# A change to a kernel

A Trainium2 kernel in Tile for eight cores. Each change is traced through the code before it is run; then its result is given, and at the end why.

## The inputs

From the reference program:

~~~python
D_MODEL = 1024
BATCH = 1
SEQ = 512
DEPTH = 2
GRID_W = 64
CTX_LEN = 256
HEAD_DIM = 64
BRANCH_W = 256
N_BRANCH = 4
A_Q_HEADS = 4
A_KV_HEADS = 2
D_Q_HEADS = 4
D_KV_HEADS = 2
FNET_GROUPS = 4
SGU_GROUPS = 4
GROUP_W = 64
CHUNK = 128
Q_BLOCK = 128
WINDOW = 128
ROPE_BASE = 10000.0
EPS = 1e-6
KV_W = 128
IN_SIZES = (BRANCH_W, KV_W, KV_W, BRANCH_W,
            BRANCH_W, KV_W, KV_W, BRANCH_W,
            BRANCH_W, BRANCH_W,
            BRANCH_W, BRANCH_W, BRANCH_W)
IN_W = 9 * BRANCH_W + 4 * KV_W
kernel_name = "hybrid_prefix_dit_block"
_drawn_inputs = setup_float32
def setup_float32(seed: int = 0) -> dict:
    key = jax.random.key(0)
    ks = jax.random.split(key, 24)
    f32 = jnp.float32
    nrm = lambda k, shape, s: jax.random.normal(k, shape, f32) * s
    return {
        'x': nrm(ks[0], (BATCH, SEQ, D_MODEL), 1.0),
        'c': nrm(ks[1], (BATCH, D_MODEL), 1.0),
        'ctx': nrm(ks[2], (BATCH, CTX_LEN, D_MODEL), 1.0),
        'c_ctx': nrm(ks[3], (D_MODEL,), 1.0),
        'norm_w': 1.0 + nrm(ks[4], (DEPTH, D_MODEL), 0.02),
        'w_ada': nrm(ks[5], (DEPTH, D_MODEL, 3 * D_MODEL), 0.5 * D_MODEL ** -0.5),
        'b_ada': nrm(ks[6], (DEPTH, 3 * D_MODEL), 0.02),
        'w_in': nrm(ks[7], (DEPTH, D_MODEL, IN_W), D_MODEL ** -0.5),
        'qn_a': 1.0 + nrm(ks[8], (DEPTH, HEAD_DIM), 0.02),
        'kn_a': 1.0 + nrm(ks[9], (DEPTH, HEAD_DIM), 0.02),
        'qn_d': 1.0 + nrm(ks[10], (DEPTH, HEAD_DIM), 0.02),
        'kn_d': 1.0 + nrm(ks[11], (DEPTH, HEAD_DIM), 0.02),
        'sink_d': nrm(ks[12], (DEPTH, D_Q_HEADS), 0.5),
        'w_fnet': nrm(ks[13], (DEPTH, FNET_GROUPS, GROUP_W, GROUP_W), GROUP_W ** -0.5),
        'w_sp': nrm(ks[14], (DEPTH, SGU_GROUPS, CHUNK, CHUNK), CHUNK ** -0.5),
        'b_sp': 1.0 + nrm(ks[15], (DEPTH, SGU_GROUPS, CHUNK), 0.02),
        'w_br': nrm(ks[16], (DEPTH, N_BRANCH, BRANCH_W, D_MODEL), BRANCH_W ** -0.5),
        'w_merge': nrm(ks[17], (DEPTH, D_MODEL, N_BRANCH * D_MODEL), D_MODEL ** -0.5),
        'b_merge': nrm(ks[18], (DEPTH, N_BRANCH * D_MODEL), 0.02),
        'w_out': nrm(ks[19], (DEPTH, D_MODEL, D_MODEL), D_MODEL ** -0.5),
    }
def setup_float32(seed=0):
    import zlib
    import numpy as np
    out = dict(_drawn_inputs(seed))
    spreads = {}
    factors = {'ctx': 5.779,
     'norm_w': 8.0,
     'b_ada': 3.632,
     'qn_a': 8.0,
     'kn_a': 8.0,
     'qn_d': 8.0,
     'kn_d': 8.0,
     'sink_d': 8.0,
     'b_sp': 8.0,
     'b_merge': 8.0}
    for name, (base, spread) in spreads.items():
        noise = np.random.default_rng([zlib.crc32(name.encode()), seed]).standard_normal(out[name].shape)
        drawn = base * np.exp(spread * noise) if base else spread * noise
        out[name] = jnp.asarray(drawn.astype(out[name].dtype))
    for name, factor in factors.items():
        out[name] = (out[name] * factor).astype(out[name].dtype)
    return out
def setup_inputs():
    return {k: jnp.asarray(v).astype(jnp.bfloat16) for k, v in setup_float32(0).items()}
~~~

## The kernel

This version passes the check below. Parts that the changes do not touch are left out, as marked.

~~~python
import numpy as np
import ml_dtypes
import concourse.bass as bass
from concourse import mybir
from contextlib import ExitStack
BF = mybir.dt.bfloat16
F16 = mybir.dt.float16
F32 = mybir.dt.float32
ACT = mybir.ActivationFunctionType
ALU = mybir.AluOpType
AX = mybir.AxisListType
GROUPS = [list(range(8))]
# ... lines 13 to 22 left out
def _tables():
# ... lines 24 to 31 left out
    tok = np.arange(512)
    inv = 10000.0 ** (-np.arange(16, dtype=np.float64) / 16)
    ar = (tok // 64)[None, :] * inv[:, None]
    ac = (tok % 64)[None, :] * inv[:, None]
# ... lines 36 to 70 left out
def kernel(tc, ins, outs):
    with ExitStack() as es:
        es.enter_context(tc.manual_schedule())
        _body(tc, ins, outs, es)
def _body(tc, ins, outs, es):
    nc = tc.nc
    out = outs[0]
    mm = nc.tensor.matmul
    act = nc.scalar.activation
    V_ = nc.vector
# ... lines 81 to 83 left out
    P = es.enter_context(tc.sbuf_pool(name="persist", bufs=1))
    W = es.enter_context(tc.sbuf_pool(name="work", bufs=1))
# ... lines 86 to 88 left out
    def ld(dst, src, eng=None):
        i = (eng or nc.sync).dma_start(out=dst, in_=src)
        if gate[0] is not None:
            tc.add_manual_dep(i.ins, gate[0].ins.name, SYNC, reason="load behind an exchange")
        return i
    def load(name, shape, dt, src, eng=None):
        t = P.tile(shape, dt, name=name)
        ld(t[:], src, eng)
        return t
    def psbig():
        return big.tile([128, 1024], F32, name="bigt")
    def pssm():
        return smp.tile([128, 512], F32, name="smt")
    def psga():
        return ga.tile([128, 512], F32, name="gat")
    owed = {}
    def bcast(cc, i, o, a, **kw):
        inc = owed.pop(i, 0) + cc.remote_dma_broadcast_einops(o, a, remote_sem=cc.sems[i], **kw)
        return lambda *aps: cc.wait_inc(cc.sems[i], inc, acquire=list(aps))
    def bcast_more(cc, i, o, a, **kw):
        owed[i] = owed.get(i, 0) + cc.remote_dma_broadcast_einops(o, a, remote_sem=cc.sems[i], **kw)
    crow = P.tile([16, 128], BF, name="crow")
    ld(crow[0:8, :], ins["c"][0].rearrange("(k p) -> k p", p=128), nc.scalar)
    ld(crow[8:16, :], ins["c_ctx"][:].rearrange("(k p) -> k p", p=128), nc.gpsimd)
    vecs = P.tile([22, 128], BF, name="vecs")
    ld(vecs[0:6, :], ins["b_ada"][:, :].rearrange("l (j p) -> (l j) p", p=128), nc.scalar)
    ld(vecs[6:22, :], ins["norm_w"][:, :].rearrange("l (j p) -> (l j) p", p=128), nc.scalar)
# ... lines 116 to 118 left out
    def load_wada(l, n):
        t = P.tile([128, 8, 384], BF, name="wada")
        v = ins["w_ada"][l].rearrange("(k p) f -> p k f", p=128)
        s = 8 // n
        for h in range(n):
            ld(t[:, s * h:s * h + s, :], v[:, s * h:s * h + s, :])
        wada[l] = t
    load_wada(0, 2)
    xtm = P.tile([128, 6, 1024], BF, name="xtm")
    for m in range(4):
        ld(xtm[:, m, :], ins["x"][0, 128 * m:128 * m + 128, :], nc.gpsimd if m % 2 else nc.sync)
# ... lines 130 to 134 left out
    def load_win(l, lo, hi):
        if win[l] is None:
            if l == 0:
                win[l] = P.tile([128, 8, 448], BF, name="win0")
            else:
                win[l] = P.tile([128, 6, 1024], BF, name="xtm")[:].rearrange("p m c -> p (m c)")[:, 0:3584].rearrange("p (k f) -> p k f", k=8)
        v = ins["w_in"][l].rearrange("(k p) f -> p k f", p=128)
# ... lines 142 to 153 left out
        for dst, off, n in parts[lo:hi]:
            ld(win[l][:, :, dst:dst + n], v[:, :, bass.ds(off, n)])
    load_win(0, 0, 2)
    eps = P.tile([128, 1], F32, name="eps")
    V_.memset(eps[:], 1e-6)
# ... lines 159 to 164 left out
    blk = P.tile([128, 128], BF, name="blk")
    V_.memset(blk[:], 0.0)
    V_.memset(blk[0:64, 0:64], 1.0 / 64)
    V_.memset(blk[64:128, 64:128], 1.0 / 64)
    eye_h = P.tile([128, 128], F16, name="eye_h")
    modt = [P.tile([128, 24, 2], F32, name=f"mod{l}") for l in range(2)]
# ... lines 171 to 173 left out
    def send_hx(cc, i, h, half):
        s = slice(4 * half, 4 * half + 4)
        bcast(cc, i, Hx[:, s].rearrange("p k (r t) -> p k r t", r=8), h[:, s, :], repeat="R p k t -> S p k R t")(Hx[:, s])
    def send_hc(cc, i, h):
        bcast(cc, i, Hc[:].rearrange("p k (r t) -> p k r t", r=8), h[:], repeat="R p k t -> S p k R t")(Hc[:])
    PARTS = ((64, 0), (32, 1))
    cca = tc.collective(replica_groups=GROUPS, shared_outs=[modt[0][:]], sems=1, stream="a")
    cc = cca.__enter__()
    pc = pssm()
    mm(pc[:, 0:16], lhsT=crow[:], rhs=eye_b[0:16, 0:16], start=True, stop=True)
    th = W.tile([128, 16], F32, name="th")
    V_.tensor_scalar(out=th[:], in0=pc[:, 0:16], scalar1=-1.0, scalar2=80.0, op0=ALU.mult, op1=ALU.min)
    act(out=th[:], in_=th[:], func=ACT.Exp)
    V_.tensor_scalar(out=th[:], in0=th[:], scalar1=1.0, scalar2=None, op0=ALU.add)
# ... lines 188 to 190 left out
    pw = psga()
    for _ in range(8):
        mm(pw[:], lhsT=warm[:, 0:128], rhs=warm[:], start=True, stop=True)
    pv_ = pssm()
# ... lines 195 to 197 left out
    def keep_warm(n):
        pw = psga()
        for _ in range(n):
            mm(pw[:], lhsT=warm[:, 0:128], rhs=warm[:], start=True, stop=True)
    acol = [None, None]
    def mod_own(l):
        pm = psga()
        for k in range(8):
            for j in range(3):
                mm(pm[:, 2 * j:2 * j + 2], lhsT=wada[l][:, k, 128 * j:128 * j + 128], rhs=scT[:, k::8],
                   start=(k == 0 and j == 0), stop=(k == 7), skip_group_check=True)
        mine = W.tile([128, 3, 2], F32, name="modmine")
        i = V_.tensor_add(mine[:], pm[:, 0:6].rearrange("p (j c) -> p j c", c=2), vt[:, 3 * l:3 * l + 3].unsqueeze(2).to_broadcast([128, 3, 2]))
        return mine, i
    def mod_send(cc, i, l, mine):
        bcast(cc, i, modt[l][:].rearrange("p (R j) c -> p R (j c)", R=8), mine[:].rearrange("p j c -> p (j c)"), repeat="R p f -> S p R f")(modt[l][:])
    def mod_send_more(cc, i, l, mine):
        bcast_more(cc, i, modt[l][:].rearrange("p (R j) c -> p R (j c)", R=8), mine[:].rearrange("p j c -> p (j c)"), repeat="R p f -> S p R f")
    def mod_cols(l):
        a = P.tile([128, 8, 2], F32, name=f"acol{l}")
        V_.scalar_tensor_tensor(out=a[:], in0=modt[l][:, 8:16, :], scalar=1.0, in1=vt[:, 6 + 8 * l:14 + 8 * l].unsqueeze(2).to_broadcast([128, 8, 2]),
                                op0=ALU.add, op1=ALU.mult)
        acol[l] = a
    class Norm:
        def __init__(self, T, j):
            self.T, self.j = T, j
            self.sq = W.tile([128, 8, T], BF, name=f"sq{j}")
            self.rs = W.tile([128, T], F32, name=f"rs{j}")
# ... lines 226 to 232 stand in the diff
                self.ps = pssm() if self.j == 0 else psga()
            for k in range(4 * half, 4 * half + 4):
                mm(self.ps[:, 0:self.T], lhsT=ones[:], rhs=self.sq[:, k, :], start=(k == 0), stop=(k == 7))
        def rstd(self):
# ... lines 237 to 275 stand in the diff
    vec2 = P.tile([14, 128], BF, name="vec2")
    ld(vec2[0:8, :], ins["b_merge"][:, :].rearrange("l (j p) -> (l j) p", p=128), nc.gpsimd)
    ld(vec2[8:10, 0:64], ins["qn_a"][:, :], nc.gpsimd)
    ld(vec2[8:10, 64:128], ins["kn_a"][:, :], nc.gpsimd)
# ... lines 280 to 285 stand in the diff
    def evac(j, k, src, on_act):
        if on_act:
            act(out=H[j][:, k, :], in_=src, func=ACT.Identity, scale=acol[0][:, k, j:j + 1], bias=modt[0][:, k, j:j + 1])
        else:
            V_.tensor_scalar(out=H[j][:, k, :], in0=src, scalar1=acol[0][:, k, j:j + 1], scalar2=modt[0][:, k, j:j + 1], op0=ALU.mult, op1=ALU.add)
    def turned_x(k):
        ps = (psga, psga, pssm, psbig)[k % 4]()
        for m in range(4):
            mm(ps[:, 128 * m:128 * m + 128], lhsT=xh[:, m, 128 * k:128 * k + 128], rhs=eye_b[:], start=True, stop=True)
        evac(0, k, ps[:, 0:512], k % 2)
    def turned_c(k, p0, p1):
        def at(i):
            return (p0, p1)[i // 2][:, 256 * (i % 2):256 * (i % 2) + 256]
        for i in range(4):
            for m in range(2):
                mm(at(i)[:, 128 * m:128 * m + 128], lhsT=xh[:, 4 + m, 128 * (k + i):128 * (k + i) + 128], rhs=eye_b[:], start=True, stop=True)
        return lambda i, on_act=False: evac(1, k + i, at(i), on_act)
    qT = P.tile([128, 768], F16, name="qT")
    kT = P.tile([128, 768], F16, name="kT")
    nc.gpsimd.memset(qT[64:128, :], 0.0)
    nc.gpsimd.memset(kT[64:128, :], 0.0)
    nc.gpsimd.memset(kT[96:97, :], 64.0)
    wmg = [None, None]
    def load_wmg(l):
        t = P.tile([128, 8, 512], BF, name=f"wmg{l}")
        v = ins["w_merge"][l].rearrange("(k p) f -> p k f", p=128)
        for h in range(4):
            ld(t[:, 2 * h:2 * h + 2, :], v[:, 2 * h:2 * h + 2, :])
        wmg[l] = t
    wbr = [None, None]
    wout = [None, None]
    def load_wbr(l):
        t = P.tile([128, 8, 1024], BF, name="wbr")
        v = ins["w_br"][l].rearrange("b w d -> (b w) d")
        ad = v[0:512, :].rearrange("(R j q) d -> j R q d", R=8, j=4, q=16)
        for j in range(4):
            ld(t[:, j, :], ad[j])
        for b in (2, 3):
            bc = v[256 * b:256 * b + 256, :].rearrange("(R j q) d -> j R q d", R=8, j=2, q=16)
            for j in range(2):
                ld(t[:, 2 * b + j, :], bc[j])
        wbr[l] = t
    def load_wout(l, n=8):
        t = P.tile([128, 8, 1024], BF, name="wout")
        v = ins["w_out"][l].rearrange("(k p) f -> p k f", p=128)
        wout[l] = t
        def part(lo, hi):
            for h in range(lo, hi):
                ld(t[:, h, :], v[:, h, :])
        part(0, n)
        return lambda: part(n, 8)
    ld(qT[64:68, :], tabs["qfar"][bass.ds(pid * 4, 4), :])
    ld(kT[64:68, :], tabs["kfar"][:, :])
    sk8 = P.tile([128, 2, 4], BF, name="sk8")
    ld(sk8[:], ins["sink_d"][:, :].rearrange("(o l) h -> o l h", o=1).to_broadcast([128, 2, 4]))
    xin = P.tile([96, 1024], BF, name="xin")
    load_wmg(0)
    ld(xin[0:64, :], ins["x"][0, bass.ds(pid * 64, 64), :])
    ld(xin[64:96, :], ins["ctx"][0, bass.ds(pid * 32, 32), :])
    load_wada(1, 4)
    wsp = P.tile([128, 2, 128], BF, name="wsp")
    ld(wsp[:], ins["w_sp"][:, bass.ds(grp, 1), :, :].rearrange("l o p q -> p (l o) q"))
    wfn = P.tile([64, 2, 32], BF, name="wfn")
    ld(wfn[:], ins["w_fnet"][:, bass.ds(grp, 1), :, bass.ds((pid % 2) * 32, 32)].rearrange("l o p q -> p (l o) q"))
    dftx = P.tile([128, 2, 4, 512], F16, name="dftx")
    dfv = tabs["dftx"][:, :].rearrange("p (a m n) -> p a m n", a=2, m=4)
    for a in range(2):
        for m in range(2):
            ld(dftx[:, a, 2 * m:2 * m + 2, :], dfv[:, a, 2 * m:2 * m + 2, :])
    dftc = P.tile([128, 2, 2, 256], F16, name="dftc")
    ld(dftc[:], tabs["dftc"][:, :].rearrange("p (a m n) -> p a m n", a=2, m=2))
# ... lines 357 to 362 left out
    wcol, skc, wspT, cw = [], [], [None, None], [None, None]
# ... lines 364 to 370 left out
    g0 = []
    def tables_qk():
        pv2 = psga()
# ... lines 374 to 377 left out
        V_.tensor_scalar(out=wc[:], in0=vt[:, 30:32], scalar1=sel32[:, 1:2], scalar2=sel32[:, 7:8], op0=ALU.mult, op1=ALU.mult)
        V_.tensor_scalar(out=wt_[:], in0=vt[:, 32:34], scalar1=sel32[:, 0:1], scalar2=sel32[:, 7:8], op0=ALU.mult, op1=ALU.mult)
        V_.tensor_add(wc[:], wc[:], wt_[:])
        for l in range(2):
            wcol.append(wc[:, l:l + 1])
    def tables_sink():
        t4 = W.tile([128, 2, 4], F32, name="t4")
        s_ = P.tile([128, 2, 1], F32, name="skc")
        G_.tensor_mul(t4[:], sk8[:], sel32[:, 2:6].unsqueeze(1).to_broadcast([128, 2, 4]))
        G_.tensor_add(t4[:, :, 0:2], t4[:, :, 0:2], t4[:, :, 2:4])
        G_.tensor_add(s_[:], t4[:, :, 0:1], t4[:, :, 1:2])
        G_.tensor_add(s_[:], s_[:], sel32[:, 6:7].unsqueeze(1).to_broadcast([128, 2, 1]))
        for l in range(2):
            skc.append(s_[:, l])
# ... lines 392 to 400 left out
    def proj(dst, w, c0, j, ks=range(8)):
        for k in ks:
            mm(dst, lhsT=w[:, k, c0:c0 + 128], rhs=H[j][:, k, :], start=(k == 0), stop=(k == 7))
    YR = [None, None]
    GR = [None, None]
    class Gates:
        def __init__(self, l, j, cc, sem0):
            self.l, self.j, self.T = l, j, 64 if j == 0 else 32
            self.Gt = W.tile([128, 4, 8, self.T], BF, name=f"Gt{j}")
            self.cc, self.sem0 = cc, sem0
# ... lines 411 to 413 left out
        def _run(self):
            l, j, T = self.l, self.j, self.T
            for c in range(4):
                if j == 0:
                    ps = psga()
                    dst = ps[:]
                else:
                    ps = psga()
# ... lines 422 to 426 left out
                if self.held is None:
                    self.out(c, dst)
                else:
                    self.held.append((c, dst))
                yield
        def out(self, c, dst):
            self.last = act(out=self.Gt[:, c], in_=dst.rearrange("p (s t) -> p s t", s=8), func=ACT.Tanh, scale=0.5, bias=hbm[:, 4 * self.l + c:4 * self.l + c + 1])
            bcast(self.cc, self.sem0 + c, GR[self.j][:, c], self.Gt[:, c], rearrange="R p S f -> S p R f")(GR[self.j][:, c], *self.also.pop(c, ()))
        def release(self):
            for c, dst in self.held:
                self.out(c, dst)
            self.held = None
        def fill(self, n):
            for _ in range(n):
                if next(self.gen, "end") == "end":
                    return
    class Merge:
        def __init__(self, l, j, Z):
            self.l, self.j, self.T, self.Z = l, j, 64 if j == 0 else 32, Z
        def y(self, c, ps, o0):
            l, j, T = self.l, self.j, self.T
            Y = YR[j]
            first = [o0 == 0, o0 == 0]
            def one(b, hh, lhsT, rhs, stop):
                o = 512 * (b % 2) + o0 + T * (2 * (b // 2) + hh)
                mm(ps[:, o:o + T], lhsT=lhsT, rhs=rhs, start=first[b % 2], stop=stop, skip_group_check=True)
                first[b % 2] = False
            for hh in range(2):
                d0 = 512 * hh + 128 * c
                for b in (2, 3):
                    for q in range(2):
                        one(b, hh, wbr[l][:, 2 * b + q, d0:d0 + 128], Y[:, 2 * b + q, :], q == 1)
            for hh in range(2):
                d0 = 512 * hh + 128 * c
                for q in range(4):
                    for b in range(2):
                        one(b, hh, wbr[l][64 * b:64 * b + 64, q, d0:d0 + 128], Y[64 * b:64 * b + 64, q, :], q == 3)
        def gate1(self, c):
            V_.tensor_scalar(out=GR[self.j][:, c], in0=GR[self.j][:, c], scalar1=1.0, scalar2=None, op0=ALU.add)
        def gatemul(self, c, ps, o0, through=False, split=False):
# ... lines 467 to 469 left out
            if split:
                ye = W.tile([128, 2, 2 * T], F16, name="yes")
                act(out=ye[:].rearrange("p s f -> p (s f)"), in_=ps[:, o0:o0 + 4 * T], func=ACT.Copy)
                V_.tensor_mul(pr[:, 1], g[:, 1], ps[:, 512 + o0:512 + o0 + 4 * T].rearrange("p (s f) -> p s f", s=2))
                V_.tensor_mul(pr[:, 0], g[:, 0], ye[:])
            elif through:
                ye = W.tile([128, 2, 2, 2 * T], F16, name=f"ye{c % 2}")
                act(out=ye[:].rearrange("p b s f -> p b (s f)"), in_=ps[:].rearrange("p (b f) -> p b f", b=2)[:, :, o0:o0 + 4 * T], func=ACT.Copy)
# ... lines 478 to 483 left out
        def pair(self, c, ps):
            T = 32
# ... lines 486 to 498 left out
    class Layer:
        def __init__(self, l):
            self.l, self.w, self.so = l, win[l], 0
            self.sq = W.tile([128, 768], BF, name="qsq")
# ... lines 503 to 507 left out
            self.mx = W.tile([128, 6], F32, name="mx")
            self.m16 = W.tile([128, 6], F16, name="m16")
            self.es = W.tile([128, 6], F32, name="es")
            self.den = W.tile([128, 6], F32, name="den")
            self.on = W.tile([128, 6, 64], F16, name="on")
            self.oc = W.tile([128, 6, 32], BF, name="oc")
            self.Gs = W.tile([128, 768], BF, name="Gs")
        def square(self, a, b):
            act(out=self.sq[:, a:b], in_=self.qk[:, a:b], func=ACT.Square)
        def sums(self, a, b):
            mm(self.ss[:, a + self.so:b + self.so], lhsT=blk[:], rhs=self.sq[:, a:b], start=True, stop=True)
        def rstd(self, a, b):
            act(out=self.rq[:, a:b], in_=self.ss[:, a + self.so:b + self.so], func=ACT.Ln, bias=eps[:])
            act(out=self.rq[:, a:b], in_=self.rq[:, a:b], func=ACT.Exp, scale=-0.5)
        def normed(self, a, b):
            V_.scalar_tensor_tensor(out=self.qn[:, a:b], in0=self.qk[:, a:b], scalar=wcol[self.l], in1=self.rq[:, a:b], op0=ALU.mult, op1=ALU.mult)
        def rot(self, pr):
            self.pr = pr
            mm(pr[:, 0:512], lhsT=ctab[:, T_ROT:T_ROT + 128], rhs=self.qn[:, 0:512], start=True, stop=True)
        def rope(self):
# ... lines 528 to 531 left out
            V_.tensor_add(kT[0:64, 0:512], t1[64:128, :], t2[64:128, :])
            V_.tensor_add(qT[0:64, 0:512], t1[0:64, :], t2[0:64, :])
        def ctx_norm(self, dst, p0, src):
            p = slice(p0, p0 + 64)
            V_.scalar_tensor_tensor(out=dst[0:64, 512:768], in0=src[p, :], scalar=wcol[self.l][p, :], in1=self.rq[p, 512:768], op0=ALU.mult, op1=ALU.mult)
        def tok(self, g, c0=0, c1=192, between=None, ps=None):
            ps = pssm() if ps is None else ps
            n = c1 - c0
            for m2 in range(2):
                if m2 == 1 and between is not None:
                    between()
                for k in range(8):
                    mm(ps[:, 192 * m2:192 * m2 + n], lhsT=htile(2 * g + m2, k), rhs=self.w[:, k, 256 + c0:256 + c1], start=(k == 0), stop=(k == 7))
            act(out=RAW[:, 2 * g:2 * g + 2, c0:c1], in_=ps[:, 0:384].rearrange("p (m c) -> p m c", m=2)[:, :, 0:n], func=ACT.Copy)
# ... lines 546 to 550 left out
        def silu_a(self, ps, a, b):
            act(out=self.zt[:, a:b], in_=ps, func=ACT.Tanh, scale=0.5)
        def silu_v(self, ps, a, b):
            V_.scalar_tensor_tensor(out=self.zs[:, a:b], in0=self.zt[:, a:b], scalar=1.0, in1=ps, op0=ALU.add, op1=ALU.mult)
        def smax(self, i):
            ps = psbig()
            lo = 0
            q = qT[:, 128 * i:128 * i + 128]
            if i < 4:
                mm(ps[:, 0:512], lhsT=q, rhs=kT[:, 0:512], start=True, stop=False)
                if i > 0:
                    mm(ps[:, 128 * (i - 1):128 * i], lhsT=eye_h[:], rhs=mask[:, 0:128], start=False, stop=(i == 3))
                if i < 3:
                    mm(ps[:, 128 * (i + 1):128 * (i + 2)], lhsT=eye_h[:], rhs=mask[:, 128:256], start=False, stop=True)
            else:
                lo = 512
            mm(ps[:, 512:768], lhsT=q, rhs=kT[:, 512:768], start=True, stop=True)
            V_.reduce_max(self.mx[:, i:i + 1], ps[:, lo:768], axis=AX.X)
        def smax_x(self, i):
            ps = psbig()
            q = qT[:, 128 * i:128 * i + 128]
            mm(ps[:, 0:512], lhsT=q, rhs=kT[:, 0:512], start=True, stop=False)
            if i > 0:
                mm(ps[:, 128 * (i - 1):128 * i], lhsT=eye_h[:], rhs=mask[:, 0:128], start=False, stop=(i == 3))
# ... lines 575 to 588 stand in the diff
            for i in range(lo, hi):
                o = 128 * (i - base)
                mm(pm[96:97, o:o + 128], lhsT=self.m16[:, i:i + 1], rhs=eye_h[:], start=True, stop=True, tile_position=(0, 96))
        def maxrow(self, pm, lo, hi, base, on_act=False):
            (nc.scalar.copy if on_act else V_.tensor_copy)(qT[96:97, 128 * lo:128 * hi], pm[96:97, 128 * (lo - base):128 * (hi - base)])
        def sinkexp(self, lo, hi):
            return act(out=self.es[:, lo:hi], in_=self.m16[:, lo:hi], func=ACT.Exp, scale=64.0, bias=skc[self.l])
        def dft(self, j, G=None):
            G = psbig() if G is None else G
            T, n, m0, d = (512, 4, 0, dftx) if j == 0 else (256, 2, 4, dftc)
            for m in range(n):
                for a in range(2):
                    mm(G[64 * a:64 * a + 64, 0:T], lhsT=RAW[:, m0 + m, 0:64], rhs=d[:, a, m, :], start=(m == 0), stop=(m == n - 1))
            return G
        def dft_out(self, G, j):
            a, b = ((0, 512), (512, 768))[j]
            act(out=self.Gs[:, a:b], in_=G[:, 0:b - a], func=ACT.Copy)
        def st(self, j):
            ps = pssm()
            mm(ps[:], lhsT=kT[:, 128 * j:128 * j + 128], rhs=qT[:, 0:512], start=True, stop=(j >= 4))
            if j < 4:
                if j > 0:
                    mm(ps[:, 128 * (j - 1):128 * j], lhsT=eye_h[:], rhs=mask[:, 0:128], start=False, stop=(j == 3))
                if j < 3:
                    mm(ps[:, 128 * (j + 1):128 * (j + 2)], lhsT=eye_h[:], rhs=mask[:, 128:256], start=False, stop=True)
            act(out=self.PT[:, j, :], in_=ps[:], func=ACT.Exp)
        def pv(self, first, j, last):
            for i in range(4):
                mm(self.acc[:, 65 * i:65 * i + 65], lhsT=self.PT[:, j, 128 * i:128 * i + 128], rhs=RAW[:, j, 128:193], start=(first and i == 0), stop=last, skip_group_check=True)
        def weigh(self, acc, lo, hi):
            n = hi - lo
            a = acc[:, 0:65 * n].rearrange("p (i c) -> p i c", c=65)
            V_.tensor_add(self.den[:, lo:hi].unsqueeze(2), a[:, :, 64:65], self.es[:, lo:hi].unsqueeze(2))
            V_.reciprocal(self.den[:, lo:hi], self.den[:, lo:hi])
            V_.tensor_mul(self.on[:, lo:hi, :], a[:, :, 0:64], self.den[:, lo:hi].unsqueeze(2).to_broadcast([128, n, 64]))
        def sgu(self, ps, lo, hi):
            n = 32 * (hi - lo)
            mm(ps[:, 0:n].rearrange("p (m c) -> p m c", c=32), lhsT=wspT[self.l], rhs=self.UV[:, lo:hi, 0:32], start=True, stop=True)
            self.sgu_v(ps, lo, hi)
        def sgu_v(self, ps, lo, hi):
            n = 32 * (hi - lo)
            V_.scalar_tensor_tensor(out=self.oc[:, lo:hi, :], in0=ps[:, 0:n].rearrange("p (m c) -> p m c", c=32), scalar=vt[:, 34 + self.l:35 + self.l],
                                    in1=self.UV[:, lo:hi, 32:64], op0=ALU.add, op1=ALU.mult)
        def out_mix(self, O, lo, hi):
            n = 128 * (hi - lo)
            mm(O[64:96, 0:n], lhsT=cw[self.l], rhs=self.Gs[:, 128 * lo:128 * hi], start=True, stop=True, tile_position=(0, 64))
            for i in range(lo, hi):
                o = 128 * (i - lo)
                mm(O[96:128, o:o + 128], lhsT=self.oc[:, i, :], rhs=eye_b[:], start=True, stop=True, tile_position=(0, 96))
        def out_att(self, O, lo, hi):
            for i in range(lo, hi):
                o = 128 * (i - lo)
                mm(O[0:64, o:o + 128], lhsT=self.on[:, i, :], rhs=eye_b[:], start=True, stop=True)
        def y(self, O, Y, j):
            a, b = ((0, 512), (512, 768))[j]
            return V_.tensor_mul(Y[:], O[:, 0:b - a].rearrange("p (s t) -> p s t", s=8), self.zs[:, a:b].rearrange("p (s t) -> p s t", s=8))
    def send_y(cc, i, Y, j):
        bcast(cc, i, YR[j][:], Y[:], rearrange="R (j q) S t -> S (R q) j t", sizes={"q": 16})(YR[j][:])
    def weigh_x(L, gx, fills, G, hooks={}):
        L.PT = W.tile([128, 6, 512], BF, name="PT")
        order = (4, 5, 0, 1, 2, 3)
        for n, j in enumerate(order):
            L.st(j)
            if n == 1:
                L.dft_out(G, 0)
                O = psbig()
                L.acc = O[:, 512:1024]
# ... lines 656 to 659 left out
            gx.fill(fills[n])
            if n == 4:
                L.out_mix(O, 0, 4)
            if n in hooks:
                hooks[n]()
        gx.fill(fills[6])
        L.pv(False, 3, True)
        L.weigh(L.acc, 0, 4)
        gx.fill(fills[7])
        L.out_att(O, 0, 4)
        Yx = W.tile([128, 8, 64], BF, name="Yx")
        return Yx, L.y(O, Yx, 0)
    for j, T in ((0, 64), (1, 32)):
        YR[j] = P.tile([128, 8, T], BF, name=f"YR{j}")
        GR[j] = P.tile([128, 4, 8, T], BF, name=f"GR{j}")
    ccb = tc.collective(replica_groups=GROUPS, shared_outs=[YR[0][:], GR[0][:], modt[1][:]], sems=5, stream="b")
    cc = ccb.__enter__()
    L = Layer(0)
    gx = Gates(0, 0, cc, 1)
    L.qk = psbig()
    z = pssm()
    for k in range(4):
        turned_x(k)
# ... lines 683 to 733 stand in the diff
    mine, _ = mod_own(1)
    mod_send_more(cc, 1, 1, mine)
    gx.also[0] = (modt[1][:],)
    L.smax(0)
    L.tok(2, ps=psga(), between=lambda: L.smax(1))
    L.gelu(0, 6)
    L.silu_a(z[:], 0, 512)
    nc.scalar.preload_act_table_set("exp_and_others")
    tables_mix(0, psga())
    L.smax(2)
    L.maxcol(0, 3)
    gx.fill(3)
    L.smax(3)
    gx.fill(2)
    pm = pssm()
    L.maxmove(pm, 0, 3, 0)
    L.maxrow(pm, 0, 3, 0, True)
    L.maxcol(3, 4)
    gx.fill(2)
    pm3 = psga()
    L.maxmove(pm3, 3, 4, 3)
    L.maxrow(pm3, 3, 4, 3)
# ... lines 756 to 761 left out
    Yx, yi = weigh_x(L, gx, (1, 1, 2, 2, 2, 2, 2, 4), G)
    send_y(cc, 0, Yx, 0)
    gx.fill(99)
    gate[0] = gx.last
# ... lines 766 to 772 left out
    gc = Gates(0, 1, cc, 2)
    gc.held = []
    def ctx_scores():
        ps = pssm()
        for j in (4, 5):
            mm(ps[:, 256 * (j - 4):256 * (j - 4) + 256], lhsT=kT[:, 128 * j:128 * j + 128], rhs=qT[:, 512:768], start=True, stop=True)
        act(out=PC[:], in_=ps[:], func=ACT.Exp)
    def ctx_values():
        acc = CT[:, 0:130]
        for j in (4, 5):
            for i in range(2):
                mm(acc[:, 65 * i:65 * i + 65], lhsT=PC[:, 256 * (j - 4) + 128 * i:256 * (j - 4) + 128 * i + 128], rhs=RAW[:, j, 128:193], start=(j == 4 and i == 0), stop=(j == 5), skip_group_check=True)
    def ctx_y():
        O = pssm()
# ... lines 787 to 789 left out
        send_y(cc, 6, Yc, 1)
    class MergeX:
        def __init__(self, l, Z):
            self.m, self.prs, self.ps = Merge(l, 0, Z), [], [None] * 4
        def y(self, c):
            self.ps[c] = psbig()
            self.m.y(c, self.ps[c], 0)
# ... lines 797 to 803 left out
    xT = [P.tile([128, 8, T], F32, name=f"xT{j}") for T, j in PARTS]
    def x_turned():
        px = psga()
        T, j = PARTS[0]
        for k in range(8):
            mm(px[:, T * k:T * k + T], lhsT=xin[0:64, 128 * k:128 * k + 128], rhs=eye_b[0:64, 0:64], start=True, stop=True)
        act(out=xT[0][:], in_=px[:].rearrange("p (k t) -> p k t", t=64), func=ACT.Copy)
    def c_turned():
        px = psga()
        for k in range(8):
            mm(px[:, 32 * k:32 * k + 32], lhsT=xin[64:96, 128 * k:128 * k + 128], rhs=eye_b[64:96, 64:96], start=True, stop=True)
        act(out=xT[1][:], in_=px[:, 0:256].rearrange("p (k t) -> p k t", t=32), func=ACT.Copy)
    L.smax(4)
    L.smax(5)
    L.maxcol(4, 6)
# ... lines 819 to 822 left out
    pm = pssm()
    L.maxmove(pm, 4, 6, 4)
    L.maxrow(pm, 4, 6, 4)
# ... lines 826 to 830 left out
    zc = pssm()
    proj(zc[:, 0:256], L.w, 128, 1)
# ... lines 833 to 837 left out
    CT = psga()
    L.dft(1, CT[:, 256:512])
    mg.mul(3)
    mod_cols(1)
    def out_x(Z, wo, po, cs):
        T = Z.shape[-1]
        for c in cs:
            if c < 3:
                for hh in range(2):
                    for d in range(8):
                        mm(po[d // 4][:, T * (d % 4):T * (d % 4) + T], lhsT=wo[:, 4 * hh + c, 128 * d:128 * d + 128], rhs=Z[:, c, hh, :], start=(c == 0 and hh == 0 and (d == 0 or d == 4 and T == 64)), stop=False, skip_group_check=True)
            else:
                for d in range(8):
                    for hh in range(2):
                        mm(po[d // 4][:, T * (d % 4):T * (d % 4) + T], lhsT=wo[:, 4 * hh + 3, 128 * d:128 * d + 128], rhs=Z[:, 3, hh, :], start=False, stop=(hh == 1), skip_group_check=True)
    pt = psbig()
    po = (pt[:, 0:512], pt[:, 512:1024])
    out_x(Zx, wout[0], po, (0,))
    ctx_values()
    L.dft_out(CT[:, 256:512], 1)
    out_x(Zx, wout[0], po, (1,))
    mm(CT[:, 192:256].rearrange("p (m c) -> p m c", c=32), lhsT=wspT[0], rhs=L.UV[:, 4:6, 0:32], start=True, stop=True)
    gc.fill(2)
    out_x(Zx, wout[0], po, (2,))
    gc.fill(2)
# ... lines 863 to 871 stand in the diff
            V_.tensor_add(x1[j][:, s[h], :], x1[j][:, s[h], :], xT[j][:, s[h], :])
            nn.square(x1[j], h)
            nn.scale(x1[j], 1, h)
    nx, nctx = Norm(64, 0), Norm(32, 1)
    update(nx, po)
    L.silu_v(zc[:, 0:256], 512, 768)
    L.weigh(CT, 4, 6)
    L.sgu_v(CT[:, 192:256], 4, 6)
    nx.sums(0)
    gc.fill(2)
    nx.sums(1)
    gc.fill(2)
    ccb.__exit__(None, None, None)
    ccx = tc.collective(replica_groups=GROUPS, shared_outs=[Hx[:], GR[1][:], YR[1][:]], sems=7, stream="c")
    cc = ccx.__enter__()
    gc.cc = cc
    O = pssm()
    L.out_mix(O, 4, 6)
    L.out_att(O, 4, 6)
    gc.fill(8)
    nx.rstd()
    nx.times(0)
    nx.shift(1, 0)
    send_hx(cc, 0, nx.h, 0)
    nx.times(1)
    nx.shift(1, 1)
    send_hx(cc, 1, nx.h, 1)
    L.y(O, Yc, 1)
    send_y(cc, 6, Yc, 1)
    gc.release()
    c_turned()
    gc.fill(99)
    tables_mix(1, pssm())
    Zc = W.tile([128, 4, 2, 32], BF, name="Zc")
    mgc = Merge(0, 1, Zc)
    G_.memset(qT[96:97, 0:512], 0.0)
    nc.scalar.preload_act_table_set("natural_log_exp_and_others")
    ccx.__exit__(None, None, None)
    FO = P.tile([128, 8, 512], BF, name="FO")
    ccf = tc.collective(replica_groups=GROUPS, shared_outs=[Hc[:], YR[0][:], GR[0][:], FO[:]], sems=8, stream="f")
    cc = ccf.__enter__()
    L = Layer(1)
    gx = Gates(1, 0, cc, 1)
    qs = psbig()
    L.qk, L.ss = qs, qs[:, 512:1024]
    z = pssm()
# ... lines 918 to 926 stand in the diff
    L.square(0, 512)
    L.sums(0, 512)
# ... lines 929 to 951 stand in the diff
    gate[0] = None
    nc.scalar.preload_act_table_set("gelu_and_others")
    L.gelu(0, 4)
    L.silu_a(z[:], 0, 512)
    nc.scalar.preload_act_table_set("natural_log_exp_and_others")
    gx.held = []
    gx.fill(2)
    for i in range(4):
# ... lines 960 to 983 stand in the diff
    send_y(cc, 5, Yx, 0)
    gx.fill(99)
    pt = (psga(), psga())
    gcol = W.tile([128, 8], F32, name="gcol")
    ghi = W.tile([128, 8], BF, name="ghi")
    glo = W.tile([128, 8], BF, name="glo")
    V_.tensor_scalar(out=gcol[:], in0=modt[1][:, 16:24, 0], scalar1=0.25, scalar2=None, op0=ALU.mult)
    V_.tensor_copy(ghi[:], gcol[:])
    V_.tensor_sub(glo[:], gcol[:], ghi[:])
    for k in range(8):
        h, c = k // 4, k % 4
        mm(pt[0][64 * h:64 * h + 64, 128 * c:128 * c + 128], lhsT=x1[0][:, k, :], rhs=eye_f[:], start=True, stop=True)
        for n, gg in enumerate((ghi, glo)):
            mm(pt[1][64 * h:64 * h + 64, 128 * c:128 * c + 128], lhsT=gg[:, k:k + 1].to_broadcast([128, 64]), rhs=eye_b[:], start=(n == 0), stop=(n == 1))
    xtok = P.tile([128, 512], F32, name="xtok")
    act(out=xtok[:], in_=pt[0][:], func=ACT.Copy)
    gtok = P.tile([128, 512], F32, name="gtok")
    act(out=gtok[:], in_=pt[1][:], func=ACT.Copy)
    Zx = W.tile([128, 4, 2, 64], BF, name="Zx")
    po = psga()
    fo = W.tile([128, 512], F32, name="fo")
    fb = [W.tile([128, 256], BF, name=f"fb{n}") for n in range(2)]
    def out_tok(c):
        for n in range(2):
            for hh in range(2):
                for h in range(2):
                    mm(po[64 * h:64 * h + 64, 256 * n:256 * n + 256], lhsT=Zx[:, c, hh, :], rhs=wout[1][:, 4 * hh + c, 512 * h + 256 * n:512 * h + 256 * n + 256],
                       start=(c == 0 and hh == 0 and n == 0), stop=(c == 3 and hh == 1), skip_group_check=True)
            if c == 3:
                s = slice(256 * n, 256 * n + 256)
                V_.tensor_mul(fo[:, s], po[:, s], gtok[:, s])
                V_.tensor_add(fb[n][:], fo[:, s], xtok[:, s])
                bcast(cc, 6 + n, FO[:, :, s], fb[n][:], repeat="R p f -> S p R f")(FO[:, :, s])
# ... lines 1017 to 1029 left out
~~~

## The check

Each version is built for the chip and then run in the instruction-level simulator with its race detector on. The run must end, and the outputs must be finite and agree with the reference within bounds. A version can fail by a data race, a semaphore race, a deadlock, NaN or inf, wrong values, a read of memory that it has not written, or a refusal by the build. The simulator fills memory that was never written with NaN and refuses most reads of bytes that still belong to an earlier tile. Tile gives a tile its slot at its first write; tiles of one tag take their slots in the order in which the code first writes them, while other ready work may be reordered; a deadlock over slots is found when the kernel is built.

## Change 1, to the kernel above

~~~diff
--- before.py
+++ after.py
@@ -226,7 +226,7 @@
             self.xa = W.tile([128, 8, T], F32, name=f"xa{j}")
             self.h = W.tile([128, 8, T], F16, name=f"hown{j}")
         def square(self, x, half):
-            s = slice(4 * half, 4 * half + 4)
+            s = slice(0, 8) if half is None else slice(4 * half, 4 * half + 4)
             act(out=self.sq[:, s, :], in_=x[:, s, :], func=ACT.Square)
         def sums(self, half):
             if half == 0:
@@ -237,39 +237,52 @@
             act(out=self.rs[:], in_=self.ps[:, 0:self.T], func=ACT.Ln, bias=eps[:])
             act(out=self.rs[:], in_=self.rs[:], func=ACT.Exp, scale=-0.5)
         def scale(self, x, l, half):
-            s = slice(4 * half, 4 * half + 4)
-            nc.gpsimd.tensor_mul(self.xa[:, s, :], x[:, s, :], acol[l][:, s, self.j:self.j + 1].to_broadcast([128, 4, self.T]))
+            s = slice(0, 8) if half is None else slice(4 * half, 4 * half + 4)
+            nc.gpsimd.tensor_mul(self.xa[:, s, :], x[:, s, :], acol[l][:, s, self.j:self.j + 1].to_broadcast([128, s.stop - s.start, self.T]))
         def times(self, half, x=None):
-            s = slice(4 * half, 4 * half + 4)
-            V_.tensor_mul(self.xa[:, s, :], (self.xa if x is None else x)[:, s, :], self.rs[:].unsqueeze(1).to_broadcast([128, 4, self.T]))
+            s = slice(0, 8) if half is None else slice(4 * half, 4 * half + 4)
+            V_.tensor_mul(self.xa[:, s, :], (self.xa if x is None else x)[:, s, :], self.rs[:].unsqueeze(1).to_broadcast([128, s.stop - s.start, self.T]))
         def shift(self, l, half):
-            s = slice(4 * half, 4 * half + 4)
-            return V_.tensor_add(self.h[:, s, :], self.xa[:, s, :], modt[l][:, s, self.j:self.j + 1].to_broadcast([128, 4, self.T]))
+            s = slice(0, 8) if half is None else slice(4 * half, 4 * half + 4)
+            return V_.tensor_add(self.h[:, s, :], self.xa[:, s, :], modt[l][:, s, self.j:self.j + 1].to_broadcast([128, s.stop - s.start, self.T]))
     ssq = P.tile([128, 6], F32, name="ssq")
     xh = P.tile([128, 6, 1024], F16, name="xh")
     junk_a = W.tile([128, 1024], BF, name="junk_a")
     junk_v = W.tile([128, 1024], BF, name="junk_v")
-    def scale_tok(m):
-        V_.tensor_scalar(out=xh[:, m, :], in0=xtm[:, m, :], scalar1=ssq[:, m:m + 1], scalar2=None, op0=ALU.mult)
-    act(out=junk_a[:], in_=xtm[:, 0, :], func=ACT.Square, accum_out=ssq[:, 0:1])
+    POS = {1: 0, 3: 1, 0: 2, 2: 3, 4: 4, 5: 5}
+    def col(m):
+        return ssq[:, POS[m]:POS[m] + 1]
+    def scale_tok(m, on_act=False):
+        if on_act:
+            act(out=xh[:, m, :], in_=xtm[:, m, :], func=ACT.Copy, scale=col(m))
+        else:
+            V_.tensor_scalar(out=xh[:, m, :], in0=xtm[:, m, :], scalar1=col(m), scalar2=None, op0=ALU.mult)
+    def sumsq_v(m, lo=0, acc=None):
+        V_.scalar_tensor_tensor(out=junk_v[:, lo:], in0=xtm[:, m, lo:], scalar=1.0, in1=xtm[:, m, lo:], op0=ALU.mult, op1=ALU.mult, accum_out=col(m) if acc is None else acc)
+    def sumsq_a(m, hi=1024, acc=None):
+        act(out=junk_a[:, 0:hi], in_=xtm[:, m, 0:hi], func=ACT.Square, accum_out=col(m) if acc is None else acc)
+    def rstd_tok(lo, hi):
+        act(out=ssq[:, lo:hi], in_=ssq[:, lo:hi], func=ACT.Ln, scale=1.0 / 1024, bias=eps[:])
+        act(out=ssq[:, lo:hi], in_=ssq[:, lo:hi], func=ACT.Exp, scale=-0.5)
+    sumsq_a(1)
     mine, mi = mod_own(0)
     mod_send(cc, 0, 0, mine)
-    def sumsq_v(m):
-        V_.scalar_tensor_tensor(out=junk_v[:], in0=xtm[:, m, :], scalar=1.0, in1=xtm[:, m, :], op0=ALU.mult, op1=ALU.mult, accum_out=ssq[:, m:m + 1])
-    def rstd_tok(lo):
-        act(out=ssq[:, lo:lo + 2], in_=ssq[:, lo:lo + 2], func=ACT.Ln, scale=1.0 / 1024, bias=eps[:])
-        act(out=ssq[:, lo:lo + 2], in_=ssq[:, lo:lo + 2], func=ACT.Exp, scale=-0.5)
-    sumsq_v(1)
-    act(out=junk_a[:], in_=xtm[:, 2, :], func=ACT.Square, accum_out=ssq[:, 2:3])
-    rstd_tok(0)
-    sumsq_v(3)
-    rstd_tok(2)
-    for m in range(4):
-        scale_tok(m)
+    sumsq_a(3)
+    rstd_tok(0, 2)
+    sumsq_v(0)
+    part = P.tile([128, 2], F32, name="part")
+    sumsq_a(2, 512, part[:, 0:1])
+    sumsq_v(2, 512, part[:, 1:2])
+    V_.tensor_add(col(2), part[:, 0:1], part[:, 1:2])
+    rstd_tok(2, 4)
+    scale_tok(1)
+    scale_tok(3)
+    scale_tok(0, True)
+    scale_tok(2)
     cca.__exit__(None, None, None)
     gate[0] = mi
+    ld(xtm[:, 4, :], ins["ctx"][0, 0:128, :], nc.gpsimd)
     load_win(0, 2, 5)
-    ld(xtm[:, 4, :], ins["ctx"][0, 0:128, :], nc.gpsimd)
     ld(xtm[:, 5, :], ins["ctx"][0, 128:256, :], nc.gpsimd)
     ctab = load("ctab", [128, T_W], F16, tabs["tab"][bass.ds(pid * 128, 128), :])
     load_win(0, 5, 9)
@@ -280,6 +293,7 @@
     ld(vec2[10:12, 0:64], ins["qn_d"][:, :], nc.gpsimd)
     ld(vec2[10:12, 64:128], ins["kn_d"][:, :], nc.gpsimd)
     ld(vec2[12:14, :], ins["b_sp"][:, bass.ds(grp, 1), :].rearrange("l o p -> (l o) p"))
+    sumsq_a(4)
     keep_warm(8)
     mod_cols(0)
     turn = [0]
@@ -575,14 +589,16 @@
             if i < 3:
                 mm(ps[:, 128 * (i + 1):128 * (i + 2)], lhsT=eye_h[:], rhs=mask[:, 128:256], start=False, stop=True)
             V_.reduce_max(self.mx[:, i:i + 1], ps[:, 0:512], axis=AX.X)
-        def smax_c(self):
-            mc = W.tile([128, 4], F32, name="mxc")
-            for g in range(2):
-                ps = psbig()
-                for i in range(2):
-                    mm(ps[:, 256 * i:256 * i + 256], lhsT=qT[:, 256 * g + 128 * i:256 * g + 128 * i + 128], rhs=kT[:, 512:768], start=True, stop=True)
-                V_.reduce_max(mc[:, 2 * g:2 * g + 2].unsqueeze(2), ps[:, 0:512].rearrange("p (i c) -> p i c", i=2), axis=AX.X)
-                V_.tensor_tensor(out=self.mx[:, 2 * g:2 * g + 2], in0=self.mx[:, 2 * g:2 * g + 2], in1=mc[:, 2 * g:2 * g + 2], op=ALU.max)
+        def maxcol_x(self):
+            self.mxs = W.tile([128, 4], F32, name="mxs")
+            V_.tensor_scalar(out=self.mxs[:], in0=self.mx[:, 0:4], scalar1=skc[self.l], scalar2=-1.0 / 64, op0=ALU.max, op1=ALU.mult)
+        def smax_c(self, g):
+            mc = W.tile([128, 2], F32, name=f"mxc{g}")
+            ps = psbig()
+            for i in range(2):
+                mm(ps[:, 256 * i:256 * i + 256], lhsT=qT[:, 256 * g + 128 * i:256 * g + 128 * i + 128], rhs=kT[:, 512:768], start=True, stop=True)
+            V_.reduce_max(mc[:].unsqueeze(2), ps[:, 0:512].rearrange("p (i c) -> p i c", i=2), axis=AX.X)
+            V_.scalar_tensor_tensor(out=self.m16[:, 2 * g:2 * g + 2], in0=mc[:], scalar=-1.0 / 64, in1=self.mxs[:, 2 * g:2 * g + 2], op0=ALU.mult, op1=ALU.min)
         def maxcol(self, lo, hi):
             V_.tensor_scalar(out=self.m16[:, lo:hi], in0=self.mx[:, lo:hi], scalar1=skc[self.l], scalar2=-1.0 / 64, op0=ALU.max, op1=ALU.mult)
         def maxmove(self, pm, lo, hi, base):
@@ -683,51 +699,46 @@
     for k in range(8):
         proj(L.qk[:, 0:512], L.w, 0, 0, (k,))
         proj(z[:], L.w, 128, 0, (k,))
-        if k == 0:
-            sumsq_v(5)
-        if k == 1:
-            act(out=junk_a[:], in_=xtm[:, 4, :], func=ACT.Square, accum_out=ssq[:, 4:5])
         if k < 4:
             turned_x(k + 4)
-        if k == 1:
-            rstd_tok(4)
+    sumsq_v(5)
+    L.square(0, 512)
+    rstd_tok(4, 6)
     scale_tok(4)
     scale_tok(5)
-    L.square(0, 512)
-    pt = psbig()
-    e = turned_c(0, pt[:, 0:512], pt[:, 512:1024])
-    e(0)
-    e(1)
     L.ss = psga()
-    L.sums(0, 512)
-    L.rstd(0, 512)
+    def mid():
+        L.sums(0, 512)
+        L.rstd(0, 512)
+    L.tok(0, between=mid)
     tables_qk()
     tables_sink()
     for T, j in PARTS:
         g = P.tile([128, 8, T], F32, name=f"g0{j}")
         G_.tensor_scalar(out=g[:], in0=modt[0][:, 16:24, j:j + 1].to_broadcast([128, 8, T]), scalar1=0.25, scalar2=None, op0=ALU.mult)
         g0.append(g)
-    def proj_c(*ks):
-        proj(L.qk[:, 512:768], L.w, 0, 1, ks)
+    pt = psbig()
+    e = turned_c(0, pt[:, 0:512], pt[:, 512:1024])
+    L.normed(0, 512)
     e(2, True)
     e(3, True)
-    L.normed(0, 512)
-    L.tok(0)
-    e = turned_c(4, psga(), psga())
     e(0)
     e(1)
+    e = turned_c(4, psga(), pssm())
     e(2, True)
     e(3, True)
-    L.rot(psbig())
+    e(0)
+    e(1)
+    L.rot(psga())
     L.rope()
-    proj_c(0, 1, 2, 3, 4, 5, 6, 7)
-    L.square(512, 768)
+    def proj_c():
+        proj(L.qk[:, 512:768], L.w, 0, 1)
+        L.square(512, 768)
+    L.tok(1, between=proj_c)
     L.ss, L.so = L.qk, 256
+    L.sums(512, 768)
+    L.rstd(512, 768)
     V_.tensor_scalar(out=hbm[:], in0=vt[:, 22:30], scalar1=0.5, scalar2=None, op0=ALU.mult)
-    def mid():
-        L.sums(512, 768)
-        L.rstd(512, 768)
-    L.tok(1, between=mid)
     nc.scalar.preload_act_table_set("gelu_and_others")
     L.ctx_norm(kT, 64, L.qk[:, 512:768])
     L.ctx_norm(qT, 0, L.qk[:, 512:768])
@@ -863,9 +874,15 @@
     out_x(Zx, wout[0], po, (3,))
     nc.scalar.preload_act_table_set("natural_log_exp_and_others")
     x1 = [P.tile([128, 8, T], F32, name=f"x1{j}") for T, j in PARTS]
-    def update(nn, po):
+    def update(nn, po, pt=None):
         T, j = nn.T, nn.j
         s = [slice(4 * h, 4 * h + 4) for h in range(2)]
+        if pt is not None:
+            V_.tensor_mul(x1[j][:], pt[:, 0:8 * T].rearrange("p (c t) -> p c t", t=T), g0[j][:])
+            V_.tensor_add(x1[j][:], x1[j][:], xT[j][:])
+            nn.square(x1[j], None)
+            nn.scale(x1[j], 1, None)
+            return
         for h in range(2):
             V_.tensor_mul(x1[j][:, s[h], :], po[h][:, 0:4 * T].rearrange("p (c t) -> p c t", t=T), g0[j][:, s[h], :])
         for h in range(2):
@@ -918,9 +935,9 @@
     proj(L.qk[:, 0:512], L.w, 0, 0, range(4))
     proj(z[:], L.w, 128, 0, range(4))
     yc = psbig()
-    for c in range(4):
+    for c in (0, 2):
         mgc.y(c, yc, 128 * c)
-    for c in (0, 2):
+        mgc.y(c + 1, yc, 128 * c + 128)
         mgc.pair(c, yc)
     proj(L.qk[:, 0:512], L.w, 0, 0, range(4, 8))
     proj(z[:], L.w, 128, 0, range(4, 7))
@@ -929,23 +946,22 @@
     proj(z[:], L.w, 128, 0, (7,))
     L.rstd(0, 512)
     L.normed(0, 512)
-    L.tok(0)
     pt = psga()
     po = (pt[:, 0:128], pt[:, 128:256])
-    out_x(Zc, wout[0], po, range(4))
+    L.tok(0, between=lambda: out_x(Zc, wout[0], po, range(4)))
     L.rot(psga())
-    update(nctx, po)
+    update(nctx, po, pt)
     def mid():
         nctx.sums(0)
         nctx.sums(1)
         nctx.rstd()
-    L.tok(1, between=mid)
+        nctx.times(None)
+        return nctx.shift(1, None)
+    last = []
+    L.tok(1, between=lambda: last.append(mid()))
+    last = last[0]
+    send_hc(cc, 0, nctx.h)
     L.rope()
-    for half in range(2):
-        nctx.times(half)
-    for half in range(2):
-        last = nctx.shift(1, half)
-    send_hc(cc, 0, nctx.h)
     gate[0] = last
     load_wbr(1)
     load_wout(1)
@@ -960,24 +976,29 @@
         L.smax_x(i)
         gx.fill(1)
     L.silu_v(z[:], 0, 512)
+    L.maxcol_x()
     kp = psbig()
     for k in range(8):
         mm(kp[:, 0:256], lhsT=L.w[:, k, 0:128], rhs=Hc[:, k, :], start=(k == 0), stop=(k == 7))
     act(out=L.sq[:, 512:768], in_=kp[:, 0:256], func=ACT.Square)
     gx.fill(2)
-    L.tok(2, 128, 192, between=lambda: mm(kp[:, 512:768], lhsT=blk[:], rhs=L.sq[:, 512:768], start=True, stop=True))
+    mm(kp[:, 512:768], lhsT=blk[:], rhs=L.sq[:, 512:768], start=True, stop=True)
     act(out=L.rq[:, 512:768], in_=kp[:, 512:768], func=ACT.Ln, bias=eps[:])
     act(out=L.rq[:, 512:768], in_=L.rq[:, 512:768], func=ACT.Exp, scale=-0.5)
+    L.tok(2, 128, 192)
     nc.scalar.preload_act_table_set("exp_and_others")
     L.ctx_norm(kT, 64, kp[:, 0:256])
+    gx.fill(3)
+    gx.release()
+    L.smax_c(0)
+    L.smax_c(1)
     gx.fill(4)
-    gx.release()
-    L.smax_c()
-    L.maxcol(0, 4)
-    gx.fill(5)
-    pm = pssm()
-    L.maxmove(pm, 0, 4, 0)
-    L.maxrow(pm, 0, 4, 0)
+    for g in range(2):
+        pm = pssm()
+        L.maxmove(pm, 2 * g, 2 * g + 2, 2 * g)
+        L.maxrow(pm, 2 * g, 2 * g + 2, 2 * g, g == 0)
+        if g == 0:
+            gx.fill(1)
     L.sinkexp(0, 4)
     G = L.dft(0)
     Yx, yi = weigh_x(L, gx, (1, 1, 2, 2, 2, 2, 2, 4), G)
~~~

### Trace

1. Hunks in order.
 - `Norm`: `square`, `scale`, `times` and `shift` accept `half=None`, meaning slice 0:8.
 - `ssq`: columns permuted by `POS`. New `part` [128,2], split sums for m=2, `scale_tok(0, True)` on ScalarE, ctx load moved ahead of `load_win(0, 2, 5)`.
 - `sumsq_a(4)` placed before `keep_warm(8)`.
 - `smax_c(g)` and `maxcol_x`: new tags `mxs`, `mxc0`, `mxc1`; `smax_c(g)` writes `m16`.
 - Layer 0 middle: reordered; `rot` moves from big to ga, one `turned_c` half from ga to sm, `proj_c` into `tok(1)`.
 - `update`: gains `pt`.
 - `mgc.y`/`pair`: interleaved.
 - Layer 1: `out_x` inside `tok(0)`; norm and `send_hc` ahead of `rope`.
 - Layer 1 maxima: two `pm` tiles, fills 3, 4, 1.

2. `ssq` columns. Is any column normalised before it is summed? `POS` gives m=1→0, 3→1, 0→2, 2→3, 4→4, 5→5. `sumsq_a(1)` and `sumsq_a(3)` write columns 0 and 1, then `rstd_tok(0, 2)`. `sumsq_v(0)` writes column 2. The split writes `part[:, 0:1]` from elements 0:512 and `part[:, 1:2]` from 512:1024, and `V_.tensor_add(col(2), part[:, 0:1], part[:, 1:2])` fills column 3 before `rstd_tok(2, 4)`. `sumsq_a(4)` and `sumsq_v(5)` precede `rstd_tok(4, 6)`. Every `scale_tok(m)` follows the rstd of its own column.

3. `scale_tok(0, True)`: is a per-partition scale legal with `ACT.Copy`? The Trainium skill's ScalarE page gives scale and bias as immediates or [128,1] pointers, and `col(0)` is an fp32 [128,1]. No bias pointer is passed. Output is f16 in SBUF. Legal.

4. `sumsq_a(4)` reads `xtm[:, 4]`. Its load is issued earlier, on the gpsimd queue, gated on `mi`, a VectorE add issued before it. ScalarE waits for the DMA, and the DMA waits for nothing later on ScalarE. The ctx-4 load does not depend on the `load_win` that now follows it. Closed.

5. The `xtm` tag is used again by layer 1's `load_win`, whose call lies in left-out lines. Its DMA must wait for `scale_tok(5)`, which now follows all eight projections and `L.square(0, 512)`. Could the projections need a load queued behind it? They read `win[0]`, `H[0]`, `modt[0]`, `acol[0]`; `load_win(0, ...)` up to part 9 and the modulation exchange are printed before Layer 0. No cycle is visible.

6. PSUM slots, layer 0. The counts of the pools are left out; two tiles each of big, sm and ga would be 4+2+2 = 8 banks, the whole of PSUM.
 - big: `turned_x(3)`, then `L.qk`, `turned_x(7)`, then `pt`; the slot beside `L.qk` passes on as each is evacuated.
 - sm: `z` stays; `turned_x(2)`, `turned_x(6)`, `tok(0)`, `turned_c(4)`'s p1, `tok(1)` follow in the other slot. `tok(0)`'s copy is issued before `turned_c(4)`; `e(2, True)` and `e(3, True)` before `tok(1)`.
 - ga: `L.ss`, `pv2`, `turned_c(4)`'s p0, `rot`. `L.ss` is last read by `L.rstd(0, 512)` inside `mid`, before `tables_qk`.
 Each next holder waits only for instructions issued earlier, so no slot cycle arises.

7. `turned_c` evacuation in order 2, 3, 0, 1. `at(2)`, `at(3)` are in p1 (ScalarE), `at(0)`, `at(1)` in p0 (VectorE): separate banks. Each call makes its own closure, so rebinding `e` is harmless. Writes go to `H[1][:, k+i]`, i = 0..3 for k = 0 and 4: all eight. `proj_c` reads them after. `xh[:, 4:6]` comes from `scale_tok(4)` and `(5)`, now ahead of the first `turned_c`.

8. `tok(1, between=proj_c)`: PE does eight matmuls into columns 0:192, eight into `L.qk[:, 512:768]`, eight into 192:384. The last group's start clears bits, not data, of a bank whose first group is complete. Then `L.sums(512, 768)` with `so=256` writes 768:1024, again leaving 512:768 data in place. `L.rstd` precedes both `ctx_norm` calls. `normed` follows `tables_qk`, which appends `wcol`.

9. `update(nctx, po, pt)`. T=32: `po[d//4]` at 32·(d%4) is `pt` column 32·d, so `pt[:, 0:256]` as (c=8, t=32) matches. `g0[1]`, `xT[1]`, `x1[1]` are [128,8,32]; `times(None)` broadcasts to [128,8,32]. One PSUM operand only. The x call passes no `pt` and takes the old path.

10. Interleaved `mgc.y`. For c=0, `first` starts both banks; c=1..3 never start. Does `pair(0)` between disturb this? The Trainium skill's PSUM page says VectorE and ScalarE neither set nor clear the bits, and no other matmul enters these banks between. So y(2) at columns 256:384 finds bits clear, overwrites, then accumulates. `pair`'s body is left out; calling it for c=0 and 2 agrees with it consuming c and c+1, both finished. Tile orders its reads against y(2) in the same bank.

11. Layer 1 ga: `pt`, `rot`, then `nctx.ps` (sums with j=1 uses `psga`). `nctx.ps` needs `pt` free, i.e. the first multiply of `update`, issued earlier. `rot` is held until `rope`, now after `times` and `shift`; those wait for `rstd`, which needs only sums. No cycle. The next ga tile comes in `gx.fill(2)`, after `rope`.

12. `last`: the lambda appends while `last` is still a list, then `last = last[0]` is shift's instruction, used by `gate[0]`. `send_hc` reads `nctx.h` after the full shift; all eight slices are written.

13. Maxima. `mxs` = −max(mx, skc)/64 over columns 0:4, after four `smax_x` calls. `m16` = min(−mc/64, mxs) = −max of all three over 64, one f16 rounding as before. g=0 writes 0:2, g=1 writes 2:4; `sinkexp(0, 4)` reads four. The reduce output is [128,2,1] against [128,2,256].

14. `qT` row 96 must be zero during the scores: both `smax_c` calls precede the first `maxrow`. For g=1, `pm` columns 0:256 go to `qT[96:97, 256:512]`. The ScalarE copy form is already used in layer 0's first `maxrow`. Two `pm` tiles fit sm, since `z` ends at `silu_v` and `tok(2)`'s tile at its copy.

15. Gate fills: 2+4+2 = 8, +3 = 11, release, +4+1 = 16, against 17 before. The generator's inner yields are left out; `gx.fill(99)` drains any rest, and the release still comes after step 8. If c takes eight steps, c=0 is held alone, c=1 is in the other ga slot, and c=2 starts only in `weigh_x`.

16. `kp`: the `blk` matmul into 512:768 follows the square of `kp[:, 0:256]`; the rq Ln/Exp follow, then `tok(2, 128, 192)` into its own sm tile. `ctx_norm` still follows rq.

17. Weighing. No fault was found. The riskiest new access is y(2) accumulating into the banks `pair(0)` has just read, closed by `first = [o0 == 0, o0 == 0]` with bits untouched by readers. Residual doubt lies in the left-out pool counts, `pair` and `rope`. The forecast is that the version passes.

Verdict before the run: it passes the check (chance of passing: 86 in 100).

### Result

The version passed the check.

## Why change 1 passed

A near version read memory that it had not written, or went out of bounds:

~~~text
concourse.bass_interp.WorkerFailure: Worker process crashed during simulation: 1 (exit code 1), 2 (exit code 1), 3 (exit code 1), 4 (exit code 1), 5 (exit code 1), 6 (exit code 1), 7 (exit code 1), 8 (exit code 1)
Worker 1 raised RuntimeError: Attempt to read data for sbuf tensor xtm_123 (id: 10) accessed memory that's uninitialized
(The other workers' errors are in this exception's `raised`, and on stderr.)
~~~

From that version to this one:

~~~diff
--- before.py
+++ after.py
@@ -280,5 +280,4 @@
     scale_tok(0, True)
     scale_tok(2)
-    sumsq_a(4)
     cca.__exit__(None, None, None)
     gate[0] = mi
@@ -295,4 +294,5 @@
     ld(vec2[10:12, 64:128], ins["kn_d"][:, :], nc.gpsimd)
     ld(vec2[12:14, :], ins["b_sp"][:, bass.ds(grp, 1), :].rearrange("l o p -> (l o) p"))
+    sumsq_a(4)
     keep_warm(8)
     mod_cols(0)
~~~

The riskiest move is `sumsq_a(4)`, the first reader of `xtm[:, 4, :]`. That slice's load is `ld(xtm[:, 4, :], ins["ctx"][0, 0:128, :], nc.gpsimd)`, printed after `cca.__exit__(None, None, None)` and `gate[0] = mi`. In the passing version `sumsq_a(4)` stands after that load, just before `keep_warm(8)`, so the tracked dependence makes the ScalarE square wait for the DMA.

The near version called `sumsq_a(4)` directly after `scale_tok(2)`, ahead of the load. The prints before that point load only `xtm[:, m, :]` for `m in range(4)`. A read traced before its writer has no write to wait for; the load then becomes a later write behind the read. All eight workers crashed, and the one error printed, Worker 1's, is "Attempt to read data for sbuf tensor xtm_123 (id: 10) accessed memory that's uninitialized", which fits slice 4. The message names the tensor, not the instruction, but this call is the only line that differs, and moving it behind the load removed the fault.

The deciding rule is program order: dependences come from the access history as the code is traced, so a load must be written before its reader. It follows from the code together with the message. No skill page is needed.

On a chip. No chip run of this version is shown, and a pass in the simulator leaves that open.

The trace in hindsight. Step 4 decided it: "Its load is issued earlier, on the gpsimd queue, gated on `mi`". That is the very order the near version lacked. Step 2's column recount holds: columns 0 and 1, 2 and 3, 4 and 5 are each filled before their `rstd_tok`. Step 17 named the interleaved `mgc.y` as the riskiest access rather than `sumsq_a(4)`; the pass settles that accumulation for the simulator only, and the slot doubts of steps 6 and 11 were settled when the kernel was built. Steps 5, 6, 10 and 15 leaned on left-out lines or assumed pool counts.

To carry over. When a read of a DMA-filled slice is moved earlier in a Tile kernel, check that the load of that exact slice is still written before it, since a load traced afterwards gives the read nothing to wait for.
